# A change to a kernel

A Trainium2 kernel in raw Bass. Each change is traced through the code before it is run; then its result is given, and at the end why.

## The inputs

From the reference program:

~~~python
D_MODEL = 1024
BATCH = 1
SEQ = 256
DEPTH = 2
DEC_BATCH = 8
DEC_SEQ = 4
PAST_LEN = 1024
PAGE_SIZE = 128
HEAD_DIM = 64
MIX_W = D_MODEL
CONV_CH = MIX_W // 4
CONV_WIDTH = 31
ATTN_GROUPS = ((128, 1), (512, 4), (2048, 16))
HEADS_PER_GROUP = (MIX_W - CONV_CH) // 2 // HEAD_DIM // len(ATTN_GROUPS)
ATTN_HEADS = HEADS_PER_GROUP * len(ATTN_GROUPS)
ATTN_W = ATTN_HEADS * HEAD_DIM
ATTN_SCALE = HEAD_DIM ** -0.5
RWKV_HEADS = (MIX_W - CONV_CH - ATTN_W) // HEAD_DIM
RWKV_W = RWKV_HEADS * HEAD_DIM
LORA_DECAY = 64
LORA_AAA = 64
LORA_GATE = 128
LNX_EPS = 64e-5
ROPE_THETA = 10000.0
MEM_TOKENS = 256
XATTN_HEADS = 4
XATTN_HEAD_DIM = D_MODEL // XATTN_HEADS
D_FF = 2816
NORM_EPS = 1e-6
A_COLS = 2 * CONV_CH
B_COLS = 3 * ATTN_W
C_COLS = 3 * RWKV_W + LORA_DECAY + LORA_AAA + LORA_GATE
IN_COLS = A_COLS + B_COLS + C_COLS
F32 = jnp.float32
kernel_name = 'hymba_conv_dilated_rwkv7_macaron_step'
~~~

The reference program's inputs, by name, type and shape:

~~~text
x_prompt: float32 [1, 256, 1024]
x_sample: float32 [8, 4, 1024]
cache_conv: float32 [2, 8, 30, 256]
cache_win1_k: float32 [2, 8, 128, 2, 64]
cache_win1_v: float32 [2, 8, 128, 2, 64]
cache_win2_k: float32 [2, 8, 512, 2, 64]
cache_win2_v: float32 [2, 8, 512, 2, 64]
cache_win3_k: float32 [2, 8, 1024, 2, 64]
cache_win3_v: float32 [2, 8, 1024, 2, 64]
state_shift: float32 [2, 8, 1408]
state_wkv: float32 [2, 8, 6, 64, 64]
cache_mem_k: float32 [2, 8, 256, 4, 256]
cache_mem_v: float32 [2, 8, 256, 4, 256]
mem_prompt: float32 [1, 256, 1024]
ffn1_norm: float32 [2, 1024]
ffn1_w_gate: float32 [2, 1024, 2816]
ffn1_w_up: float32 [2, 1024, 2816]
ffn1_w_down: float32 [2, 2816, 1024]
mix_norm: float32 [2, 1024]
w_in: float32 [2, 1024, 3072]
w_out: float32 [2, 1024, 1024]
conv_w: float32 [2, 31, 256]
conv_b: float32 [2, 256]
conv_ln_g: float32 [2, 256]
conv_ln_b: float32 [2, 256]
rwkv_shift_mix: float32 [2, 1408]
rwkv_w0: float32 [2, 384]
rwkv_w_up: float32 [2, 64, 384]
rwkv_a0: float32 [2, 384]
rwkv_a_up: float32 [2, 64, 384]
rwkv_g_up: float32 [2, 128, 384]
rwkv_k_k: float32 [2, 384]
rwkv_k_a: float32 [2, 384]
rwkv_r_k: float32 [2, 6, 64]
rwkv_lnx_g: float32 [2, 384]
rwkv_lnx_b: float32 [2, 384]
xattn_norm: float32 [2, 1024]
mem_norm: float32 [2, 1024]
xattn_w_q: float32 [2, 1024, 1024]
xattn_w_kv: float32 [2, 1024, 2048]
xattn_w_o: float32 [2, 1024, 1024]
ffn2_norm: float32 [2, 1024]
ffn2_w_gate: float32 [2, 1024, 2816]
ffn2_w_up: float32 [2, 1024, 2816]
ffn2_w_down: float32 [2, 2816, 1024]
final_norm: float32 [1024]
~~~

## The kernel

This version passes the check below. Parts that the changes do not touch are left out, as marked.

~~~python
from contextlib import ExitStack
import numpy as np
import concourse.bass as bass
from concourse import mybir
F32 = mybir.dt.float32
F32R = mybir.dt.float32r
ALU = mybir.AluOpType
ACT = mybir.ActivationFunctionType
AX_X = mybir.AxisListType.X
P = 128
DEPTH, D_MODEL, D_FF = 2, 1024, 2816
TP, DEC_BATCH, DEC_SEQ = 256, 8, 4
TS = DEC_BATCH * DEC_SEQ
T = TP + TS
PAST_LEN = 1024
MEM = 256
KT = D_MODEL // P
FT = D_FF // P
HD = 64
# ... lines 20 to 22 left out
G = len(GROUPS)
CACHED = tuple(min(w, PAST_LEN) for w, _ in GROUPS)
ATTN_SCALE, X_SCALE = HD ** -0.5, 256 ** -0.5
NORM_EPS, CONV_EPS, LNX_EPS = 1e-6, 1e-5, 64e-5
# ... lines 27 to 33 stand in the diff
IN_CUT = (18, 20)
C_LO, C_G, C_K, C_R, C_V = 0, 1, 2, 5, 8
NC_TILES = 11
IN_TILES = 24
# ... lines 38 to 71 left out
for _name, _n in (("ffn1", 8), ("mix", 8), ("xattn", 8), ("mem", 8), ("ffn2", 8), ("final", 8), ("conv_w", 2 * TAPS),
                  ("conv_b", 2), ("conv_g", 2), ("conv_beta", 2), ("shift", NC_TILES), ("w0", J), ("a0", J),
                  ("k_k", J), ("k_a", J), ("r_k", J), ("lnx_g", J), ("lnx_b", J), ("state_shift", NC_TILES * 8),
                  ("lora", 2 * J * P)):
    PAR[_name] = NPAR
# ... lines 77 to 83 stand in the diff
def constants():
    c = np.zeros((P, NCON), np.float32)
    def put(name, a, rows=P):
        a = np.asarray(a, np.float32).reshape(rows, -1)
        c[:rows, CON[name]:CON[name] + a.shape[1]] = a
    i = np.arange(P)
    put("ident", np.eye(P))
    put("ones", np.ones((P, P)))
    put("heads", i[:, None] // HD == i[None] // HD)
    turn = np.zeros((P, P))
    for m in range(P):
        turn[m + 32 if m % HD < 32 else m - 32, m] = -1.0 if m % HD < 32 else 1.0
    put("turn", turn)
    half = HD // 2
    inv = np.power(np.float32(10000.0), -np.arange(half, dtype=np.float32) / np.float32(half)).astype(np.float32)
    pos = np.concatenate([np.arange(TP), np.tile(PAST_LEN + np.arange(DEC_SEQ), DEC_BATCH)]).astype(np.float32)
    ang = (inv[i % half][:, None] * pos[None]).astype(np.float32)
    put("cos", np.cos(ang))
    put("sin", np.sin(ang))
    mask = np.full((P, 2, G, TP), NEG)
    for qt in range(2):
        q = qt * P + i[:, None]
        k = np.arange(TP)[None]
        for g, (win, dil) in enumerate(GROUPS):
            mask[:, qt, g][(q >= k) & (q - k <= win) & ((q - k) % dil == 0)] = 0
    put("mask", mask)
# ... lines 110 to 116 left out
            ms[b, :, t, 0, P + DEC_SEQ * b:P + DEC_SEQ * b + t + 1] = 0
            ms[b, :, t, 1:, P + DEC_SEQ * b + t] = 0
    put("mask_s", ms.reshape(4, 2, 8, -1).transpose(1, 0, 2, 3), rows=64)
# ... lines 120 to 127 stand in the diff
    small = [level(1), level(2), level(1).T, same & (t < s), same & (t <= s), same & (t <= s)]
    put("s_masks", np.concatenate([m[:TS, :TS] for m in small], 1), rows=TS)
    put("s_batch", i[:TS, None] // DEC_SEQ == np.arange(DEC_BATCH)[None], rows=TS)
# ... lines 131 to 133 left out
    put("scan", keep)
    return c
class Line:
    def __init__(self, sem, known):
        self.sem, self.n, self.at, self.last = sem, 0, {}, None
        self.known, self.total = known if known else ({}, 1)
    def done(self, ins, name=None):
        if ins is not self.last:
            self.n += 1
            ins.then_inc(self.sem, 1)
            self.last = ins
        if name is not None:
            assert self.at.setdefault(name, self.n) == self.n, name
        return ins
    def begin_layer(self):
        self.n = 0
    def per_layer(self):
        return max((c for name, c in self.at.items() if name[0] != "final"), default=0)
    def value(self, l, name):
        return l * self.total + (self.total + (self.known.get(name, 1) if self.known else 1))
# ... lines 154 to 157 left out
def program(nc, x_in, mem_in, stream, small, consts, conv_hist, wkv_in, copies, outs, known=None):
    (y_out, conv_out, kv_out, shift_out, wkv_p_out, wkv_s_out, memk_out, memv_out) = outs
    known = known or {}
    with ExitStack() as ctx:
        def sb(name, shape):
# ... lines 163 to 169 stand in the diff
            return nc.alloc_sbuf_tensor_at(name, shape, F32R, offset=offset)
        h_mem = sb("h_mem", [P, 2, KT, T])
        h_at = nc.sbuf_base - 2 * KT * T * 4
        h, h_free = h_mem[:, 0], h_mem[:, 1]
        h_lo, h_hi = split_at("h_lo", [P, KT, T], h_at), split_at("h_hi", [P, KT, T], h_at + KT * T * 4)
        w_hi = ctx.enter_context(nc.sbuf_tensor("w_hi", [P, NW, UNIT], F32R))
        w_lo = ctx.enter_context(nc.sbuf_tensor("w_lo", [P, NW, UNIT], F32R))
# ... lines 177 to 179 left out
        halves = sb("halves", [P, 2 * J])[:]
# ... lines 181 to 184 left out
        def c(name, n, rows=P, at=0):
            return con[0:rows, CON[name] + at:CON[name] + at + n]
        ident, ones, heads = c("ident", P), c("ones", P), c("heads", P)
        top = [0]
        def take(*dims):
            n = int(np.prod(dims))
            v = arena[:, top[0]:top[0] + n]
            top[0] += n
            assert top[0] <= ARENA, top[0]
            if len(dims) == 1:
                return v
            names = "abcd"[:len(dims)]
            return v.rearrange(f"p ({' '.join(names)}) -> p {' '.join(names)}",
                               **{k: d for k, d in zip(names[1:], dims[1:])})
# ... lines 199 to 228 left out
        xs = take(NC_TILES, T)
# ... lines 230 to 233 left out
        a_p, b_p, k_p, r_p = (take(J, T) for _ in range(4))
        gz, oT = (take(J, T) for _ in range(2))
        bon = h_free[:, 0:J, :]
        turned = h_free[:, J, :]
# ... lines 238 to 244 left out
        ld, cl, w_c, w_p, w_i = (take(J, T) for _ in range(5))
        aa, kk = (take(J, T) for _ in range(2))
        k2 = xs[:, C_K:C_K + J, :]
# ... lines 248 to 261 stand in the diff
        usel, vsel = take(DEC_BATCH, P), take(DEC_BATCH, P)
        sm = take(2, 6, J * TS)
        sy = take(2, J * TS)
# ... lines 265 to 270 left out
        vtok = tok[:, 0:2, :].rearrange("p c (g d) -> p c g d", g=G)
        vtok_s = tok[:, 2, :].rearrange("p (g d) -> p g d", g=G)
        sp_ = take(2, G * TP)
        spT = take(2, G, 2, P)
        qbd = h_free[:, J + 1, 0:G * 64].rearrange("p (g c) -> p g c", g=G)
# ... lines 276 to 290 left out
        tensor_done, vector_done, scalar_done = sem("tensor_done"), sem("vector_done"), sem("scalar_done")
# ... lines 292 to 301 left out
        TL, VL, SL, PL = (Line(s, known.get(n)) for s, n in ((tensor_done, "t"), (vector_done, "v"), (scalar_done, "s"),
                                                             (pool_done, "p")))
        store_known = known.get("stores", {})
        stores = {}
        block = ctx.enter_context(nc.Block())
        @block.sync
        def _(sp):
# ... lines 309 to 314 left out
            for l in range(DEPTH):
                for n in range(NSLAB):
                    held = n - NSLOT if n >= NSLOT else n + NSLOT * (ROUNDS - (n >= REST))
                    line, name = (VL, ("lo", UNIT_OF_SLAB[held] + 1)) if held in UNIT_OF_SLAB else (TL, ("slab", held))
# ... lines 319 to 323 left out
                    if n % 5 == 4 and n // 5 < len(copies):
                        src, dst = copies[n // 5]
                        sp.dma_start(dst[l], src[l]).then_inc(copied, 16)
            sp.wait_ge(copied, 16 * 6 * DEPTH)
        @block.gpsimd
        def _(pool):
            n_stores = [0]
            def store(dst, src, name):
                pool.dma_start(dst, src).then_inc(stored, 16)
# ... lines 333 to 419 left out
        def _(pe):
# ... lines 421 to 423 left out
            for l in range(DEPTH):
                TL.begin_layer()
                free = [None] * 8
                def claim(b, released_by):
                    if free[b] is not None:
                        pe.wait_ge(*reached(l, *free[b]))
                    free[b] = released_by
# ... lines 431 to 433 left out
                def split(u, k):
                    pe.wait_ge(vector_done, VL.value(l, ("lo", u)))
# ... lines 436 to 449 left out
                def ffn(tag):
# ... lines 451 to 465 left out
                    for q in range(2 * FT):
# ... lines 467 to 472 left out
                        for d in range(4):
# ... lines 474 to 476 left out
                            s_ = slice(d * P, (d + 1) * P)
                            i = mm3(bank[b][:, 0:T], (hi[:, q % 2, s_], lo_[:, q % 2, s_]), (hid_hi[:, t, :], hid_lo[:, t, :]),
# ... lines 479 to 483 left out
                def columns(tag, first, tiles, src, src_name, banks, reader):
                    for t in tiles:
                        b = banks[t % len(banks)]
                        claim(b, reader(t))
                        hi, lo_ = split(first + t, KT)
                        for k in range(KT):
                            if t == 0:
                                pe.wait_ge(*reached(l, *src_name(k)))
                            i = mm3(bank[b][:, 0:src[0].shape[2]], (hi[:, k, :], lo_[:, k, :]), (src[0][:, k, :], src[1][:, k, :]),
# ... lines 493 to 508 left out
                for kind, rows, off, src in ((0, slice(0, 64), 0, tmp[0:64, 0, :]), (1, slice(64, P), 0, xs[64:P, C_LO, :]),
                                             (2, slice(0, P), J * P, xs[:, C_G, :])):
                    for j in range(J):
                        b = (kind * J + j) % 7
                        claim(b, (SL, ("lora", kind, j)))
                        i = mm(bank[b][:, 0:T], lora[rows, off + j * P:off + (j + 1) * P], src, start=True, stop=True)
# ... lines 515 to 521 left out
                for j in range(J):
                    claim(3 + j, (SL, ("bonus", j)))
                    pe.wait_ge(vector_done, VL.value(l, ("rkr", J - 1)))
                    TL.done(mm(bank[3 + j][:, 0:T], heads, oT[:, j, :], start=True, stop=True), ("bonus", j))
                def vt(j, ct):
                    return xs[:, C_V + j, ct * P:(ct + 1) * P] if ct < 2 else xs[:, C_V + j, TP:T]
                def tile(a, j, ct):
                    return a[:, j, ct * P:(ct + 1) * P] if ct < 2 else a[:, j, TP:T]
                def hh_rows(a, hh):
                    return a[hh * HD:(hh + 1) * HD]
                pair_of = ((a_p, b_p), (b_p, a_p), (k_p, a_p), (b_p, r_p), (k_p, r_p))
                def pair(ct, kind, banks):
                    for hh in range(2):
                        claim(banks[hh], (VL, ("pair", ct, kind, hh)))
                    for j in range(J):
                        for hh in range(2):
                            i = mm(bank[banks[hh]][:, j * P:(j + 1) * P], hh_rows(tile(pair_of[kind][0], j, ct), hh),
                                   hh_rows(tile(pair_of[kind][1], j, ct), hh), start=True, stop=True)
                            if j == J - 1:
                                TL.done(i, ("pair", ct, kind, hh))
                def token_rows(ct, kind, b):
                    claim(b, (SL, ("tok", ct, kind)))
                    for j in range(J):
# ... lines 545 to 578 stand in the diff
                    pe.wait_ge(vector_done, VL.value(l, ("pair", ct, 2, 1)))
                    if ct:
                        pe.wait_ge(vector_done, VL.value(l, ("state", 0)))
                    for j in range(J):
                        o = bank[6][:, j * P:(j + 1) * P]
                        if ct:
# ... lines 585 to 601 stand in the diff
                    claim(5, (VL, ("state", ct)))
                    pe.wait_ge(scalar_done, SL.value(l, ("u", ct)))
                    pe.wait_ge(scalar_done, SL.value(l, ("tok", ct, 1)))
                    pe.wait_ge(vector_done, VL.value(l, ("pair", ct, 4, 1)))
                    for j in range(J):
                        o = bank[4][:, j * P:(j + 1) * P]
                        if ct:
                            mm(o, st[:, j * P:(j + 1) * P], tile(r_p, j, ct), start=True, stop=False, skip_group_check=True)
                        for n in range(2):
# ... lines 611 to 621 stand in the diff
                    claim(b, (VL, ("rope", i6)))
                    pe.wait_ge(scalar_done, SL.value(l, ("in", 15 + i6)))
                    i = mm(bank[b][:, 0:T], c("turn", P), qkv[:, i6, :], start=True, stop=True)
                    TL.done(i, ("turn", i6))
# ... lines 626 to 633 stand in the diff
                    if m == 0:
                        pe.wait_ge(vector_done, VL.value(l, "k_and_r"))
                    if m < 3:
# ... lines 637 to 653 stand in the diff
                    turn(i6)
                solved(1)
                for i6 in range(3, 2 * G):
# ... lines 657 to 660 left out
                for kind, (lhs, rhs) in enumerate(((a_p, b_p), (b_p, a_p), (k_p, a_p), (b_p, r_p), (k_p, r_p))):
                    for j in range(J):
                        o = (kind * J + j) * TS
                        for hh in range(2):
                            i = mm(bank[hh][0:TS, o:o + TS], hh_rows(tile(lhs, j, 2), hh), hh_rows(tile(rhs, j, 2), hh),
# ... lines 666 to 668 left out
                for kind, src in enumerate((b_p, k_p, None)):
                    claim(2 + kind, (SL, ("tok", 2, kind)))
                    for j in range(J):
                        s_ = vt(j, 2) if src is None else tile(src, j, 2)
                        i = nc.tensor.transpose(bank[2 + kind][0:TS, j * P:(j + 1) * P], s_, ident)
                    TL.done(i, ("tok", 2, kind))
                claim(5, (SL, "s_r0"))
                pe.wait_ge(wkv_landed, 16 * l + 16)
                for j in range(J):
                    for b_ in range(DEC_BATCH):
                        col = TP + b_ * DEC_SEQ
                        for hh in range(2):
                            i = mm(bank[5][hh * HD:(hh + 1) * HD, j * TS + b_ * DEC_SEQ:j * TS + (b_ + 1) * DEC_SEQ],
                                   hh_rows(wkv_s[:, j, b_], hh), hh_rows(a_p[:, j, col:col + DEC_SEQ], hh), start=True, stop=True)
# ... lines 683 to 687 left out
                for hh in range(2):
                    for j in range(J):
                        s_ = slice(j * TS, (j + 1) * TS)
                        i = mm(bank[0][0:TS, (hh * J + j) * TS:(hh * J + j + 1) * TS], sm[0:TS, hh, 1, s_], sm[0:TS, hh, 2, s_],
# ... lines 692 to 694 left out
                for hh in range(2):
                    for j in range(J):
                        s_ = slice(j * TS, (j + 1) * TS)
                        i = mm(bank[1][0:TS, (hh * J + j) * TS:(hh * J + j + 1) * TS], sm[0:TS, hh, 0, s_], sy[0:TS, hh, s_],
# ... lines 699 to 702 left out
                pe.wait_ge(scalar_done, SL.value(l, ("tok", 2, 2)))
                for j in range(J):
                    o = bank[6][0:TS, j * P:(j + 1) * P]
                    mm(o, tmp_s[:, j * TS:(j + 1) * TS], ident, start=True, stop=False, skip_group_check=True)
                    for hh in range(2):
                        i = mm(o[:, hh * HD:(hh + 1) * HD], sm[0:TS, hh, 3, j * TS:(j + 1) * TS],
                               tok2[0:TS, 2, j * P + hh * HD:j * P + (hh + 1) * HD], start=False, stop=True,
# ... lines 710 to 714 left out
                for j in range(J):
                    for hh in range(2):
                        s_ = slice(j * P + hh * HD, j * P + (hh + 1) * HD)
                        i = mm(bank[7][0:TS, s_], sm[0:TS, hh, 2, j * TS:(j + 1) * TS], rm2[0:TS, s_], start=True, stop=True)
# ... lines 719 to 721 left out
                for j in range(J):
                    for n in range(2):
                        for hh in range(2):
                            s_ = slice(j * P + hh * HD, j * P + (hh + 1) * HD)
                            oo = bank[4][hh * HD:(hh + 1) * HD, j * TS:(j + 1) * TS]
# ... lines 727 to 735 left out
                def next_states(j):
# ... lines 737 to 739 left out
                    for n, sel_ in enumerate((usel, vsel)):
                        for hh in range(2):
                            o, s_ = bank[b][hh * HD:(hh + 1) * HD, :], slice(j * P + hh * HD, j * P + (hh + 1) * HD)
# ... lines 743 to 774 left out
                def scores(u):
                    hh, qt = divmod(u, 2)
                    n = (qt + 1) * P
                    r_ = slice(hh * HD, (hh + 1) * HD)
# ... lines 779 to 911 left out
                for n in range(4):
                    for mt in range(2):
                        claim(V_BANKS[n * 2 + mt], (SL, ("vx", n * 2 + mt)))
                    for half in range(2):
                        u = kv_unit(KT + 2 * n + half)
                        hi, lo_ = split(u, KT // 2)
                        for mt in range(2):
                            for k4 in range(KT // 2):
                                k, s_ = half * (KT // 2) + k4, slice(mt * P, (mt + 1) * P)
# ... lines 921 to 978 left out
        def _(act):
# ... lines 980 to 982 left out
            for l in range(DEPTH):
                SL.begin_layer()
                def copy(out, in_, name=None):
                    return SL.done(nc.scalar.copy(out, in_), name)
# ... lines 987 to 1036 left out
                def project(t):
# ... lines 1038 to 1045 left out
                    elif t in (12, 14):
# ... lines 1047 to 1053 left out
                SL.done(fn(tmp[:, 1, :], xs[:, C_G, :], ACT.Tanh, scale=0.5), "g_tanh")
                SL.done(fn(tmp[0:64, 0, :], xs[0:64, C_LO, :], ACT.Tanh), "lo_tanh")
                for t in range(IN_CUT[0] - 2, IN_CUT[0]):
                    project(t)
                act.wait_ge(vector_done, VL.value(l, "halves"))
                for kind in range(3):
                    for j in range(J):
# ... lines 1061 to 1064 left out
                        else:
                            SL.done(fn((ld, aa)[kind][:, j, :], bank[b][:, 0:T], ACT.Tanh, scale=0.5,
                                       bias=halves[:, kind * J + j:kind * J + j + 1]), ("lora", kind, j))
# ... lines 1068 to 1083 left out
                for j in range(J):
                    act.wait_ge(tensor_done, TL.value(l, ("bonus", j)))
                    copy(bon[:, j, :], bank[3 + j][:, 0:T], ("bonus", j))
                act.wait_ge(vector_done, VL.value(l, "primed"))
# ... lines 1088 to 1114 stand in the diff
                act.wait_ge(tensor_done, TL.value(l, "s_r0"))
                copy(tmp_s, bank[5][:, 0:J * TS], "s_r0")
                act.wait_ge(tensor_done, TL.value(l, "s_y"))
# ... lines 1118 to 1123 left out
                copy(oT[:, :, TP:T], bank[4][:, 0:J * TS].rearrange("p (j t) -> p j t", j=J), ("o", 2))
# ... lines 1125 to 1127 left out
                SL.done(fn(tmp_ln, oT, ACT.Square), "ln_sq")
                act.wait_ge(tensor_done, TL.value(l, ("conv", "var")))
                SL.done(fn(yc2[:, 0, :], bank[7][:, 0:T], ACT.Sqrt, bias=CONV_EPS, scale=1.0 / 256), "conv_std")
                for j in range(J):
                    act.wait_ge(tensor_done, TL.value(l, ("ln_var", j)))
                    SL.done(fn(tmp_ln[:, j, :], bank[(3, 5, 6)[j]][:, 0:T], ACT.Sqrt, bias=LNX_EPS, scale=1.0 / HD), ("ln_var", j))
# ... lines 1134 to 1150 left out
                for u in range(5):
                    if u < 4:
                        probs(u)
                    if u:
# ... lines 1155 to 1164 left out
                        r_ = slice(hh * HD, (hh + 1) * HD)
                        copy(h[r_, 2:2 + G, qt * P:(qt + 1) * P], bank[6 + hh][r_, 0:G * P].rearrange("p (g c) -> p g c", g=G),
# ... lines 1167 to 1189 left out
                for hh in range(2):
                    r_ = slice(hh * HD, (hh + 1) * HD)
# ... lines 1192 to 1219 left out
                def xexp(u):
                    src = bank[u // 2][:, (u % 2) * MEM:(u % 2 + 1) * MEM] if u < 8 else bank[u - 4][:, 0:MEM]
# ... lines 1222 to 1238 left out
                def sample_probs_T():
                    act.wait_ge(vector_done, VL.value(l, "pz_clear"))
                    act.wait_ge(tensor_done, TL.value(l, ("xpT", 8)))
                    for kt in range(2):
                        src = bank[6][:, kt * P:(kt + 1) * P].rearrange("p (h b t) -> p h b t", h=4, b=DEC_BATCH)
# ... lines 1244 to 1271 left out
        def _(dve):
# ... lines 1273 to 1276 left out
            cp = nc.vector.tensor_copy
            for l in range(DEPTH):
                VL.begin_layer()
                def settle():
                    dve.wait_ge(vector_done, VL.so_far(l))
# ... lines 1282 to 1345 left out
                for ch in range(2):
# ... lines 1347 to 1349 left out
                    settle()
# ... lines 1351 to 1359 left out
                D(ts(xs[:, C_G, :], tmp[:, 1, :], 0.5, 0.5, ALU.mult, ALU.add), "lo_gate")
                for j in range(J):
                    D(ts(kk[:, j, :], xs[:, C_K + j, :], pr("k_k", j), None, ALU.mult), "kk" if j == J - 1 else None)
# ... lines 1363 to 1366 left out
                D(ts(ld, ld, -HALF_DECAY, -HALF_DECAY, ALU.mult, ALU.add))
                settle()
                fl = lambda a: a.rearrange("p j t -> p (j t)")
                D(nc.vector.tensor_tensor_scan(fl(cl), c("scan", J * T), fl(ld), 0.0, ALU.mult, ALU.add))
                settle()
                for ct in range(2):
                    D(cp(mids[:, :, ct:ct + 1], cl[:, :, ct * P + 63:ct * P + 64]))
                settle()
# ... lines 1375 to 1378 left out
                settle()
# ... lines 1380 to 1384 left out
                D(ts(aa, aa, 0.5, 0.5, ALU.mult, ALU.add))
                settle()
                for j in range(J):
                    D(ts(a_p[:, j, :], aa[:, j, :], -1.0, pr("k_a", j), ALU.add, ALU.mult))
                settle()
                D(stt(k2, a_p, 1.0, k2, ALU.add, ALU.mult))
                settle()
                for j in range(J):
                    D(stt(oT[:, j, :], xs[:, C_R + j, :], pr("r_k", j), k2[:, j, :], ALU.mult, ALU.mult), ("rkr", j))
# ... lines 1394 to 1397 left out
                settle()
                D(nc.vector.reciprocal(tmp, tmp))
                settle()
                D(tt(kk, kk, tmp, ALU.mult))
                settle()
# ... lines 1403 to 1405 left out
                settle()
                D(tt(b_p, b_p, w_i, ALU.mult), "primed")
                D(tt(k_p, k2, w_i, ALU.mult))
                D(tt(r_p, xs[:, C_R:C_R + J, :], w_c, ALU.mult), "k_and_r")
                dve.wait_ge(scalar_done, SL.value(l, "w_mid"))
                D(tt(wend[:, :, 0:1], w_c[:, :, P - 1:P], wmid1, ALU.mult))
                D(cp(wend[:, :, 1:2], w_c[:, :, TP - 1:TP]))
                D(cp(wend[:, :, 2:], w_c[:, :, TP + DEC_SEQ - 1:T:DEC_SEQ]))
                settle()
                def b3(mask, n=J):
                    return mask.unsqueeze(1).to_broadcast([mask.shape[0], n, mask.shape[1]])
                def j3(a):
                    return a.rearrange("p (j s) -> p j s", j=J)
                def pair(ct, kind, banks):
# ... lines 1420 to 1446 stand in the diff
                        D(tt(st, st, bank[5][:, 0:J * P], ALU.add))
                        settle()
                    for j in range(J):
                        s_ = slice(j * P, (j + 1) * P)
                        D(stt(st[:, s_], st[:, s_] if ct else bank[5][:, s_], wend[:, j, ct:ct + 1], heads, ALU.mult, ALU.mult),
                          ("state", ct) if j == J - 1 else None)
                def rope(i6):
                    dve.wait_ge(tensor_done, TL.value(l, ("turn", i6)))
                    D(tt(turned, bank[2 + i6 % 2][:, 0:T], c("sin", T), ALU.mult), ("rope", i6))
                    D(tt(qkv[:, i6, :], qkv[:, i6, :], c("cos", T), ALU.mult))
                    settle()
# ... lines 1458 to 1470 stand in the diff
                    level(0, m)
                    if m < 3:
                        pair(0, 2 + m, (2, 3))
                    if m < len(LEVELS) - 1:
                        low_blocks(1, m + 1)
                    level(1, m)
                pair(1, 2, (2, 3))
                state(0)
                pair(1, 3, (2, 3))
                pair(1, 4, (0, 1))
# ... lines 1481 to 1483 left out
                def own(g, hh):
                    return qkv[hh * HD:(hh + 1) * HD, g, TP:T].rearrange("p (d e t) -> p e d t", e=2, t=DEC_SEQ)
                def query_rows():
# ... lines 1487 to 1489 left out
                    settle()
                    q6 = qbd.rearrange("p g (e d h t) -> p g e d h t", e=2, d=4, h=2)
                    for hh in range(2):
                        r_ = slice(hh * HD, (hh + 1) * HD)
                        for g in range(G):
                            D(cp(q6[r_, g, :, :, hh], own(g, hh)))
                        D(cp(q_own[r_, :, :, 4 * hh:4 * hh + 4], own(0, hh)))
                        D(cp(q_own[r_, :, :, 32 + 4 * hh:32 + 4 * hh + 100:33], own(1, hh)))
                        for t2 in range(2):
                            o = 160 + 4 * hh + 34 * t2
                            D(cp(q_own[r_, :, :, o:o + 2], own(2, hh)[:, :, :, 2 * t2:2 * t2 + 2]),
                              "q_rows" if (hh, t2) == (1, 1) else None)
                sm_mask = c("s_masks", 6 * TS, rows=TS).rearrange("p (k s) -> p k s", k=6)
                i32 = ident[0:TS, 0:TS]
                for hh in range(2):
# ... lines 1505 to 1507 left out
                    D(tt(so[:, 0], pv[:, 0], b3(sm_mask[:, 0]), ALU.mult))
                    D(tt(so[:, 1], pv[:, 0], b3(sm_mask[:, 1]), ALU.mult))
                    D(tt(so[:, 2:6], pv[:, 1:5], sm_mask[:, 2:6].unsqueeze(2).to_broadcast([TS, 4, J, TS]), ALU.mult), ("s_pair", hh))
                    settle()
                    D(tt(so[:, 0], so[:, 0], b3(i32), ALU.add))
                    D(tt(so[:, 2], so[:, 2], b3(i32), ALU.add), ("s_masked", hh))
                settle()
                dve.wait_ge(tensor_done, TL.value(l, "s_xinc"))
                D(tt(sm[0:TS, :, 2], sm[0:TS, :, 2], bank[1][0:TS, 0:2 * J * TS].rearrange("p (h c) -> p h c", h=2), ALU.add), "s_x")
                sel = c("s_batch", DEC_BATCH, rows=TS).unsqueeze(2).to_broadcast([TS, DEC_BATCH, P])
                def select(j):
                    s_ = slice(j * P, (j + 1) * P)
                    if j:
                        dve.wait_ge(tensor_done, TL.value(l, ("s_state", j - 1)))
                    D(tt(vsel[0:TS], b3(tok2[0:TS, 2, s_], DEC_BATCH), sel, ALU.mult))
                    dve.wait_ge(scalar_done, SL.value(l, ("u", 2)))
                    D(tt(usel[0:TS], b3(um2[0:TS, s_], DEC_BATCH), sel, ALU.mult), ("s_sel", j))
                def next_states(j):
                    dve.wait_ge(tensor_done, TL.value(l, ("s_state", j)))
                    w = wkv_s[:, j]
                    D(tt(w, w, bank[j][:, :].rearrange("p (b v) -> p b v", b=DEC_BATCH), ALU.add), ("s_state", j))
                    settle()
                    D(tt(w, w, wend[:, j, 2:].unsqueeze(2).to_broadcast([P, DEC_BATCH, HD]), ALU.mult), "wkv_s" if j == J - 1 else None)
                dve.wait_ge(scalar_done, SL.value(l, ("tok", 2, 2)))
# ... lines 1532 to 1534 left out
                for ch in range(2):
                    D(stt(ycv[:, ch, :], bank[7][:, 0:T], -1.0 / 256, ycv[:, ch, :], ALU.mult, ALU.add),
                      "conv_mean" if ch else None)
                for j in range(J):
                    dve.wait_ge(tensor_done, TL.value(l, ("ln_mu", j)))
                    D(stt(oT[:, j, :], bank[(3, 5, 6)[j]][:, 0:T], -1.0 / HD, oT[:, j, :], ALU.mult, ALU.add), ("ln_mu", j))
# ... lines 1541 to 1570 left out
                mask = c("mask", 2 * G * TP).rearrange("p (q g k) -> p q g k", q=2, g=G)
# ... lines 1572 to 1639 left out
                def row_max(hd):
                    src, u = two_units(hd)
                    dve.wait_ge(tensor_done, TL.value(l, ("xs", u.stop - 1)))
# ... lines 1643 to 1645 left out
                def weigh(hd):
                    src, u = two_units(hd)
# ... lines 1648 to 1653 left out
                dve.wait_ge(tensor_done, TL.value(l, ("xs", 7)))
# ... lines 1655 to 1689 left out
def pack_ffn(i, l, tag):
    gate, up = (i[tag + n][l].reshape(D_MODEL, FT, P) for n in ("_w_gate", "_w_up"))
    both = pack_columns(np.stack([gate, up], 2).reshape(D_MODEL, 2 * D_FF))
# ... lines 1693 to 1716 left out
    return np.stack([parts[name][n] for name, n in ORDER])
# ... lines 1718 to 1729 left out
def tokens(xp, xs_):
    both = np.concatenate([xp.reshape(TP, D_MODEL), xs_.reshape(TS, D_MODEL)], 0)
# ... lines 1732 to 1753 left out
def build(nc, arrays, known):
# ... lines 1755 to 1757 left out
    for g in (1, 2, 3):
        for n in "kv":
            size = (CACHED[g - 1] - DEC_SEQ) * P
            dst = nc.dram_tensor(f"out_win{g}{n}", (DEPTH, DEC_BATCH, size), F32, kind="ExternalOutput").ap()
# ... lines 1762 to 1792 left out
    return tuple(np.ascontiguousarray(a) for a in out)
# ... lines 1794 to 1802 left out
~~~

## The check

Each version is built for the chip and then run in the instruction-level simulator with its race detector on. The run must end, and the outputs must be finite and agree with the reference within bounds. A version can fail by a data race, a semaphore race, a deadlock, NaN or inf, wrong values, a read of memory that it has not written, or a refusal by the build. The simulator fills memory that was never written with NaN and refuses most reads of bytes that still belong to an earlier tile. The race detector takes semaphore waits and drains, with what follows from them, as order. Queue order serves between TensorE's matmuls and transposes, except in the row-tile case below; on another engine it does not order a compute instruction's write after an earlier compute instruction's read, whatever the distance. It also counts as data races, when nothing orders them, two engines on one PSUM bank and 32-partition quadrant, reads included; two matmuls from different row tiles of one tiling mode into one bank and quadrant; and two Pool instructions in which different Q7 cores both read or both write the same 16 partitions, the cores being counted from each operand's start partition. A wait on an engine's compute instruction covers its earlier compute instructions. Most reads of SBUF or PSUM bytes last written under another tensor's name are refused, padding included.

## Change 1, to the kernel above

~~~diff
--- before.py
+++ after.py
@@ -27,7 +27,8 @@
 HALF_DECAY = 0.5 * float(np.exp(-0.5))
 NEG = -1e30
 J = 3
-LEVELS = (2, 4, 8, 16, 32, 64)
+LEVELS = (2, 4, 8, 16, 32)
+HC = 2 * J * HD
 CHUNKS = 7 * 32 + 8
 K_BANKS = (1, 2, 3, 6, 0, 7)
 V_BANKS = (6, 7, 6, 7, 0, 1, 2, 3)
@@ -77,7 +78,7 @@
     NPAR += _n
 CON, NCON = {}, 0
 for _name, _n in (("ident", P), ("ones", P), ("heads", P), ("turn", P), ("cos", T), ("sin", T), ("mask", 2 * G * TP),
-                  ("mask_s", G * (P + TS)), ("level1", 2 * P), ("levels", len(LEVELS) * P), ("strict", P), ("upper", P),
+                  ("mask_s", G * (P + TS)), ("ident64", HD), ("level1", 2 * HD), ("levels", len(LEVELS) * HD), ("strict", P), ("upper", P),
                   ("s_masks", 6 * TS), ("s_batch", DEC_BATCH), ("scan", J * T)):
     CON[_name] = NCON
     NCON += _n
@@ -120,8 +121,11 @@
     t, s = i[:, None], i[None]
     def level(m):
         return (t // (2 * m) == s // (2 * m)) & (t % (2 * m) >= m) & (s % (2 * m) < m)
-    put("level1", np.concatenate([level(1), level(1).T], 1))
-    put("levels", np.concatenate([level(m) for m in LEVELS], 1))
+    def blocks(a):
+        return np.where(i[:, None] < HD, a[:, 0:HD], a[:, HD:P])
+    put("ident64", blocks(np.eye(P)))
+    put("level1", np.concatenate([blocks(level(1)), blocks(level(1).T)], 1))
+    put("levels", np.concatenate([blocks(level(m)) for m in LEVELS], 1))
     put("strict", (t < s))
     put("upper", (t <= s))
     same = (t // DEC_SEQ == s // DEC_SEQ)
@@ -163,7 +167,8 @@
             return ctx.enter_context(nc.sbuf_tensor(name, shape, F32))
         def sem(name):
             return ctx.enter_context(nc.semaphore(name))
-        bank = [ctx.enter_context(nc.psum_tensor(f"bank{i}", [P, 512], F32)) for i in range(8)]
+        banks8 = ctx.enter_context(nc.psum_tensor("bank", [P, 8, 512], F32))
+        bank = [banks8[:, i, :] for i in range(8)]
         slots = sb("slots", [P, NSLOT, SLAB])
         x = sb("x", [P, KT, T])
         def split_at(name, shape, offset):
@@ -248,14 +253,14 @@
         top[0] = base2
         tmp = take(J, T)
         top[0] = base2
-        lab0, tm0, xm0, lo0, ym0, lak, lrb, lrk = (take(2, J * P) for _ in range(8))
+        blocks0 = [take(HC) for _ in range(6)]
+        xfull = [take(2 * J, P) for _ in range(2)]
+        lak, lrb, lrk = (take(2, J * P) for _ in range(3))
         rm, um, st = (take(J * P) for _ in range(3))
         tok = take(3, J * P)
-        pairs_of = [a.rearrange("p (h c) -> p h c", h=2) for a in
-                    (xs[:, 0:8, :].rearrange("p c t -> p (c t)")[:, i * 2 * J * P:(i + 1) * 2 * J * P] for i in range(3))]
-        ym1 = h_free[:, J + 1:, :].rearrange("p c t -> p (c t)")[:, 0:2 * J * P].rearrange("p (h c) -> p h c", h=2)
-        lab, tm, xm = ([a, b] for a, b in zip((lab0, tm0, xm0), pairs_of))
-        lo, ym = [lo0, tok[:, 0:2, :]], [ym0, ym1]
+        blocks1 = [xs[:, 0:8, :].rearrange("p c t -> p (c t)")[:, i * HC:(i + 1) * HC] for i in range(6)]
+        lab, tm, xm, lo, ym, corner = zip(blocks0, blocks1)
+        toks = [tok, h_free[:, J + 1:, :].rearrange("p c t -> p (c t)").rearrange("p (k c) -> p k c", k=3)]
         wkv_s = take(J, DEC_BATCH, HD)
         ycv, prod = take(2, T), take(2, 2, T)
         top[0] = base2
@@ -545,34 +550,52 @@
                         s_ = vt(j, ct) if kind == 2 else tile((b_p, k_p)[kind], j, ct)
                         i = nc.tensor.transpose(bank[b][:, j * P:(j + 1) * P], s_, ident)
                     TL.done(i, ("tok", ct, kind))
+                def diag_pair(ct, kind, banks):
+                    for hh in range(2):
+                        claim(banks[hh], (VL, ("diag", ct, kind)))
+                    for j in range(J):
+                        lhs, rhs = (tile(a, j, ct) for a in pair_of[kind])
+                        for e in range(2):
+                            for hh in range(2):
+                                own = slice(e * HD, (e + 1) * HD)
+                                if kind == 0 and e == 1:
+                                    o = bank[banks[hh]][own, 0:HC].rearrange("p (o c) -> p o c", o=2)[:, :, j * HD:(j + 1) * HD]
+                                    r = hh_rows(rhs, hh).rearrange("p (o c) -> p o c", o=2)
+                                else:
+                                    o = bank[banks[hh]][own, (J + j) * HD:(J + j + 1) * HD]
+                                    r = hh_rows(rhs, hh)[:, own]
+                                i = mm(o, hh_rows(lhs, hh)[:, own], r, start=True, stop=True)
+                    TL.done(i, ("diag", ct, kind))
+                def block_products(b, lhs, rhs, halves):
+                    for h6 in range(2 * J):
+                        s_ = slice(h6 * HD, (h6 + 1) * HD)
+                        for r_, o_ in halves:
+                            i = mm(bank[b][o_, s_], lhs[r_, s_], rhs[r_, s_], start=True, stop=True)
+                    return i
+                top_, low_ = slice(0, HD), slice(HD, P)
+                both = ((top_, top_), (low_, low_))
                 def level_y(ct, m):
-                    for hh in range(2):
-                        b = 4 * ct + hh
-                        claim(b, (SL, ("y", ct, m, hh)))
-                        pe.wait_ge(vector_done, VL.value(l, ("lo", ct, m)))
-                        pe.wait_ge(vector_done, VL.value(l, ("x", ct, m - 1, hh) if m else ("x0", ct, hh)))
-                        for j in range(J):
-                            s_ = slice(j * P, (j + 1) * P)
-                            i = mm(bank[b][:, s_], lo[ct][:, hh, s_], xm[ct][:, hh, s_], start=True, stop=True)
-                        TL.done(i, ("y", ct, m, hh))
+                    claim(4 * ct, (SL, ("y", ct, m)))
+                    if m == 0:
+                        pe.wait_ge(scalar_done, SL.value(l, ("lab", ct)))
+                    if m < len(LEVELS):
+                        pe.wait_ge(vector_done, VL.value(l, ("lo", ct, m) if m else ("diag", ct, 0)))
+                    pe.wait_ge(vector_done, VL.value(l, ("x", ct, m - 1) if m else ("x0", ct)))
+                    if m < len(LEVELS):
+                        i = block_products(4 * ct, lo[ct], xm[ct], both)
+                    else:
+                        i = block_products(4 * ct, corner[ct], xm[ct], ((low_, top_),))
+                    TL.done(i, ("y", ct, m))
                 def level_inc(ct, m):
-                    for hh in range(2):
-                        b = 4 * ct + 2 + hh
-                        claim(b, (VL, ("x", ct, m, hh)))
-                        pe.wait_ge(scalar_done, SL.value(l, ("y", ct, m, hh)))
-                        pe.wait_ge(vector_done, VL.value(l, ("t", ct, m - 1, hh) if m else ("t0", ct, hh)))
-                        for j in range(J):
-                            s_ = slice(j * P, (j + 1) * P)
-                            i = mm(bank[b][:, s_], tm[ct][:, hh, s_], ym[ct][:, hh, s_], start=True, stop=True)
-                        TL.done(i, ("xinc", ct, m, hh))
-                        if m == len(LEVELS) - 1:
-                            continue
-                        b = 4 * ct + hh
-                        claim(b, (VL, ("t", ct, m, hh)))
-                        for j in range(J):
-                            s_ = slice(j * P, (j + 1) * P)
-                            i = mm(bank[b][:, s_], ym[ct][:, hh, s_], tm[ct][:, hh, s_], start=True, stop=True)
-                        TL.done(i, ("tinc", ct, m, hh))
+                    last = m == len(LEVELS)
+                    claim(4 * ct + 1, (SL, ("xfull", ct)) if last else (VL, ("x", ct, m)))
+                    pe.wait_ge(scalar_done, SL.value(l, ("y", ct, m)))
+                    pe.wait_ge(vector_done, VL.value(l, ("t", ct, m - 1) if m else ("t0", ct)))
+                    TL.done(block_products(4 * ct + 1, tm[ct], ym[ct], both[:1] if last else both), ("xinc", ct, m))
+                    if last:
+                        return
+                    claim(6 + ct, (VL, ("t", ct, m)))
+                    TL.done(block_products(6 + ct, ym[ct], tm[ct], both[:1] if m == len(LEVELS) - 1 else both), ("tinc", ct, m))
                 def right_sides(ct):
                     claim(6, (SL, ("r", ct)))
                     pe.wait_ge(scalar_done, SL.value(l, ("tok", ct, 2)))
@@ -585,17 +608,17 @@
                             mm(o, tile(a_p, j, ct), st[:, j * P:(j + 1) * P], start=True, stop=False, skip_group_check=True)
                         for hh in range(2):
                             i = mm(o[:, hh * HD:(hh + 1) * HD], lak[:, hh, j * P:(j + 1) * P],
-                                   tok[:, 2, j * P + hh * HD:j * P + (hh + 1) * HD], start=ct == 0, stop=True,
+                                   toks[ct][:, 2, j * P + hh * HD:j * P + (hh + 1) * HD], start=ct == 0, stop=True,
                                    skip_group_check=True)
                     TL.done(i, ("r", ct))
                 def solved(ct):
                     claim(7, (SL, ("u", ct)))
                     pe.wait_ge(scalar_done, SL.value(l, ("r", ct)))
-                    pe.wait_ge(vector_done, VL.value(l, ("x", ct, len(LEVELS) - 1, 1)))
+                    pe.wait_ge(scalar_done, SL.value(l, ("xfull", ct)))
                     for j in range(J):
                         for hh in range(2):
                             s_ = slice(j * P + hh * HD, j * P + (hh + 1) * HD)
-                            i = mm(bank[7][:, s_], xm[ct][:, hh, j * P:(j + 1) * P], rm[:, s_], start=True, stop=True)
+                            i = mm(bank[7][:, s_], xfull[ct][:, hh * J + j, :], rm[:, s_], start=True, stop=True)
                     TL.done(i, ("u", ct))
                 def outputs_and_state(ct):
                     claim(4, (SL, ("o", ct)))
@@ -611,11 +634,11 @@
                             for hh in range(2):
                                 s_ = slice(j * P + hh * HD, j * P + (hh + 1) * HD)
                                 oo = bank[4][hh * HD:(hh + 1) * HD, j * P:(j + 1) * P]
-                                mm(oo, tok[:, 2, s_] if n else um[:, s_], (lrk if n else lrb)[:, hh, j * P:(j + 1) * P],
+                                mm(oo, toks[ct][:, 2, s_] if n else um[:, s_], (lrk if n else lrb)[:, hh, j * P:(j + 1) * P],
                                    start=ct == 0 and n == 0, stop=n == 1, skip_group_check=True)
                         s_ = slice(j * P, (j + 1) * P)
-                        mm(bank[5][:, s_], tok[:, 0, s_], um[:, s_], start=True, stop=False)
-                        i = mm(bank[5][:, s_], tok[:, 1, s_], tok[:, 2, s_], start=False, stop=True)
+                        mm(bank[5][:, s_], toks[ct][:, 0, s_], um[:, s_], start=True, stop=False)
+                        i = mm(bank[5][:, s_], toks[ct][:, 1, s_], toks[ct][:, 2, s_], start=False, stop=True)
                     TL.done(i, ("o_state", ct))
                 def turn(i6):
                     b = 2 + i6 % 2
@@ -626,8 +649,8 @@
                 pe.wait_ge(vector_done, VL.value(l, "primed"))
                 for ct in range(2):
                     for kind in range(2):
-                        pair(ct, kind, (4 * ct + 2 * kind, 4 * ct + 2 * kind + 1))
-                for m in range(len(LEVELS)):
+                        diag_pair(ct, kind, (4 * ct + 2 * kind, 4 * ct + 2 * kind + 1))
+                for m in range(len(LEVELS) + 1):
                     level_y(0, m)
                     level_y(1, m)
                     level_inc(0, m)
@@ -637,17 +660,19 @@
                         pair(0, 2 + m, (2, 3))
                     elif m == 3:
                         token_rows(0, 2, 2)
+                        token_rows(0, 0, 3)
+                    elif m == 4:
+                        token_rows(0, 1, 2)
+                    else:
+                        right_sides(0)
                     level_inc(1, m)
-                token_rows(0, 0, 0)
-                token_rows(0, 1, 1)
-                right_sides(0)
+                solved(0)
+                token_rows(1, 2, 0)
                 pair(1, 2, (2, 3))
-                solved(0)
                 outputs_and_state(0)
-                token_rows(1, 2, 0)
+                token_rows(1, 0, 7)
                 pair(1, 3, (2, 3))
                 pair(1, 4, (0, 1))
-                token_rows(1, 0, 7)
                 token_rows(1, 1, 2)
                 right_sides(1)
                 for i6 in range(3):
@@ -1088,27 +1113,59 @@
                 act.dma_start(wkv_s, wkv_in[l]).then_inc(wkv_landed, 16)
                 def token_rows(ct, kind, b):
                     act.wait_ge(tensor_done, TL.value(l, ("tok", ct, kind)))
-                    copy(tok[:, kind], bank[b][:, 0:J * P], ("tok", ct, kind))
+                    copy(toks[ct][:, kind], bank[b][:, 0:J * P], ("tok", ct, kind))
+                for ct in range(2):
+                    b = 4 * ct
+                    act.wait_ge(tensor_done, TL.value(l, ("diag", ct, 0)))
+                    copy(lab[ct].rearrange("p (h c) -> p h c", h=2), banks8[:, b:b + 2, HC // 2:HC])
+                    copy(corner[ct][HD:P].rearrange("p (h c) -> p h c", h=2), banks8[HD:P, b:b + 2, 0:HC // 2], ("lab", ct))
+                def level_y(ct, m):
+                    r_ = slice(0, P) if m < len(LEVELS) else slice(0, HD)
+                    act.wait_ge(tensor_done, TL.value(l, ("y", ct, m)))
+                    copy(ym[ct][r_], bank[4 * ct][r_, 0:HC], ("y", ct, m))
+                def heads6(a):
+                    return a.rearrange("p (h c) -> p h c", h=2 * J)
+                def own_blocks(ct):
+                    act.wait_ge(vector_done, VL.value(l, ("x", ct, len(LEVELS) - 1)))
+                    for e in range(2):
+                        own = slice(e * HD, (e + 1) * HD)
+                        copy(xfull[ct][own, :, own], heads6(xm[ct])[own])
+                def last_block(ct):
+                    act.wait_ge(tensor_done, TL.value(l, ("xinc", ct, len(LEVELS))))
+                    copy(xfull[ct][0:HD, :, HD:P], heads6(bank[4 * ct + 1][0:HD, 0:HC]), ("xfull", ct))
+                def right_sides(ct):
+                    act.wait_ge(tensor_done, TL.value(l, ("r", ct)))
+                    copy(rm, bank[6][:, 0:J * P], ("r", ct))
+                def solved(ct):
+                    act.wait_ge(tensor_done, TL.value(l, ("u", ct)))
+                    copy(um, bank[7][:, 0:J * P], ("u", ct))
+                def outputs(ct):
+                    act.wait_ge(tensor_done, TL.value(l, ("o_state", ct)))
+                    copy(oT[:, :, ct * P:(ct + 1) * P], bank[4][:, 0:J * P].rearrange("p (j t) -> p j t", j=J), ("o", ct))
                 for m in range(len(LEVELS)):
-                    for ct in range(2):
-                        for hh in range(2):
-                            act.wait_ge(tensor_done, TL.value(l, ("y", ct, m, hh)))
-                            copy(ym[ct][:, hh], bank[4 * ct + hh][:, 0:J * P], ("y", ct, m, hh))
+                    level_y(0, m)
+                    level_y(1, m)
                     if m == 3:
                         token_rows(0, 2, 2)
-                token_rows(0, 0, 0)
-                token_rows(0, 1, 1)
-                for ct in range(2):
-                    if ct:
-                        token_rows(1, 2, 0)
-                        token_rows(1, 0, 7)
-                        token_rows(1, 1, 2)
-                    act.wait_ge(tensor_done, TL.value(l, ("r", ct)))
-                    copy(rm, bank[6][:, 0:J * P], ("r", ct))
-                    act.wait_ge(tensor_done, TL.value(l, ("u", ct)))
-                    copy(um, bank[7][:, 0:J * P], ("u", ct))
-                    act.wait_ge(tensor_done, TL.value(l, ("o_state", ct)))
-                    copy(oT[:, :, ct * P:(ct + 1) * P], bank[4][:, 0:J * P].rearrange("p (j t) -> p j t", j=J), ("o", ct))
+                        token_rows(0, 0, 3)
+                    elif m == 4:
+                        token_rows(0, 1, 2)
+                level_y(0, len(LEVELS))
+                act.wait_ge(vector_done, VL.value(l, "zeroed"))
+                own_blocks(0)
+                level_y(1, len(LEVELS))
+                last_block(0)
+                right_sides(0)
+                own_blocks(1)
+                last_block(1)
+                solved(0)
+                token_rows(1, 2, 0)
+                outputs(0)
+                token_rows(1, 0, 7)
+                token_rows(1, 1, 2)
+                right_sides(1)
+                solved(1)
+                outputs(1)
                 for kind in range(3):
                     act.wait_ge(tensor_done, TL.value(l, ("tok", 2, kind)))
                     copy(tok2[0:TS, kind], bank[2 + kind][0:TS, 0:J * P], ("tok", 2, kind))
@@ -1420,27 +1477,37 @@
                     for hh in range(2):
                         src = j3(bank[banks[hh]][:, 0:J * P])
                         dve.wait_ge(tensor_done, TL.value(l, ("pair", ct, kind, hh)))
-                        if kind == 0:
-                            D(cp(lab[ct][:, hh], bank[banks[hh]][:, 0:J * P]))
-                            D(tt(j3(tm[ct][:, hh]), src, b3(c("level1", P)), ALU.mult), ("pair", ct, kind, hh))
-                        elif kind == 1:
-                            D(tt(j3(xm[ct][:, hh]), src, b3(c("level1", P, at=P)), ALU.mult), ("pair", ct, kind, hh))
-                        else:
-                            D(tt(j3((lak, lrb, lrk)[kind - 2][:, hh]), src, b3(c("strict" if kind == 2 else "upper", P)), ALU.mult),
-                              ("pair", ct, kind, hh))
+                        D(tt(j3((lak, lrb, lrk)[kind - 2][:, hh]), src, b3(c("strict" if kind == 2 else "upper", P)), ALU.mult),
+                          ("pair", ct, kind, hh))
+                def h6(a):
+                    return a.rearrange("p (h s) -> p h s", h=2 * J)
+                def own_blocks(b):
+                    return banks8[:, b:b + 2, HC // 2:HC].rearrange("p h (j s) -> p h j s", j=J)
+                def hj(a):
+                    return a.rearrange("p (h j s) -> p h j s", h=2, j=J)
+                def every_head(mask):
+                    return mask.unsqueeze(1).unsqueeze(1).to_broadcast([P, 2, J, HD])
+                def first_level(ct):
+                    b = 4 * ct
+                    dve.wait_ge(tensor_done, TL.value(l, ("diag", ct, 0)))
+                    D(tt(hj(tm[ct]), own_blocks(b), every_head(c("level1", HD)), ALU.mult))
+                    D(tt(hj(lo[ct]), own_blocks(b), every_head(c("levels", HD)), ALU.mult), ("diag", ct, 0))
+                    dve.wait_ge(tensor_done, TL.value(l, ("diag", ct, 1)))
+                    D(tt(hj(xm[ct]), own_blocks(b + 2), every_head(c("level1", HD, at=HD)), ALU.mult), ("diag", ct, 1))
+                    settle()
+                    D(tt(h6(xm[ct]), h6(xm[ct]), b3(c("ident64", HD), 2 * J), ALU.add), ("x0", ct))
+                    D(tt(h6(tm[ct]), h6(tm[ct]), b3(c("ident64", HD), 2 * J), ALU.add), ("t0", ct))
                 def low_blocks(ct, m):
-                    lab6, lo6 = (a[ct].rearrange("p h (j s) -> p (h j) s", j=J) for a in (lab, lo))
-                    if m:
-                        dve.wait_ge(tensor_done, TL.value(l, ("y", ct, m - 1, 1)))
-                    D(tt(lo6, lab6, b3(c("levels", P, at=m * P), 2 * J), ALU.mult), ("lo", ct, m))
+                    if m == 1:
+                        dve.wait_ge(scalar_done, SL.value(l, ("lab", ct)))
+                    dve.wait_ge(tensor_done, TL.value(l, ("y", ct, m - 1)))
+                    D(tt(h6(lo[ct]), h6(lab[ct]), b3(c("levels", HD, at=m * HD), 2 * J), ALU.mult), ("lo", ct, m))
                 def level(ct, m):
-                    for hh in range(2):
-                        dve.wait_ge(tensor_done, TL.value(l, ("xinc", ct, m, hh)))
-                        D(tt(xm[ct][:, hh], xm[ct][:, hh], bank[4 * ct + 2 + hh][:, 0:J * P], ALU.add), ("x", ct, m, hh))
-                    for hh in range(2):
-                        if m < len(LEVELS) - 1:
-                            dve.wait_ge(tensor_done, TL.value(l, ("tinc", ct, m, hh)))
-                            D(tt(tm[ct][:, hh], tm[ct][:, hh], bank[4 * ct + hh][:, 0:J * P], ALU.add), ("t", ct, m, hh))
+                    dve.wait_ge(tensor_done, TL.value(l, ("xinc", ct, m)))
+                    D(tt(xm[ct], xm[ct], bank[4 * ct + 1][:, 0:HC], ALU.add), ("x", ct, m))
+                    r_ = slice(0, HD) if m == len(LEVELS) - 1 else slice(0, P)
+                    dve.wait_ge(tensor_done, TL.value(l, ("tinc", ct, m)))
+                    D(tt(tm[ct][r_], tm[ct][r_], bank[6 + ct][r_, 0:HC], ALU.add), ("t", ct, m))
                 def state(ct):
                     dve.wait_ge(tensor_done, TL.value(l, ("o_state", ct)))
                     if ct:
@@ -1458,13 +1525,9 @@
                     D(tt(qkv[:, i6, :], qkv[:, i6, :], turned, ALU.add), "roped" if i6 == 2 * G - 1 else None)
                     settle()
                 for ct in range(2):
-                    for kind in range(2):
-                        pair(ct, kind, (4 * ct + 2 * kind, 4 * ct + 2 * kind + 1))
-                    settle()
-                    for hh in range(2):
-                        D(tt(j3(tm[ct][:, hh]), j3(tm[ct][:, hh]), b3(ident), ALU.add), ("t0", ct, hh))
-                        D(tt(j3(xm[ct][:, hh]), j3(xm[ct][:, hh]), b3(ident), ALU.add), ("x0", ct, hh))
-                    low_blocks(ct, 0)
+                    first_level(ct)
+                for ct in range(2):
+                    D(nc.vector.memset(xfull[ct][HD:P, :, 0:HD], 0.0), "zeroed" if ct else None)
                 for m in range(len(LEVELS)):
                     if m < len(LEVELS) - 1:
                         low_blocks(0, m + 1)
~~~

### Trace

1. The hunks, in order.
- LEVELS drops 64, and HC = 2*3*64 = 384 is new.
- The CON table gains ident64, and level1 and levels become 64 wide.
- constants() builds them with blocks().
- One PSUM tensor `banks8` [P,8,512] replaces eight tensors.
- The arena gets six HC blocks and two xfull; chunk 1 blocks lie on xs[:, 0:8], and toks[1] on h_free.
- PE: diag_pair, block_products, level_y, level_inc, right_sides, solved, state products, and the main order.
- ACT: lab and corner copies, single y copies, own_blocks, last_block, and a new order.
- DVE: first_level, low_blocks, level, xfull memset.

2. Space. The old arena part was 8*768 = 6144 words. The new one is 6*384 + 2*768 + 3*768 = 2304 + 1536 + 2304 = 6144, so it is unchanged. Chunk 1 uses 6*384 = 2304 words, which is 8*288, exactly xs tiles 0 to 7. toks[1] uses h_free tiles 4 to 7, 4*288 = 1152 = 3*384. The shapes close.

3. Do the block products mix row tiles in one bank and quadrant? `both = ((top_, top_), (low_, low_))` sends rows 0-63 to partitions 0-63 and rows 64-127 to 64-127. Row tile 0 stays in quadrants 0,1 and row tile 64 in quadrants 2,3. In diag_pair the bank is chosen by hh, and hh is also the row half, so each bank sees one row tile. The final corner product `((low_, top_),)` enters quadrants 0,1 from row tile 64, but `claim(4 * ct, ...)` first waits on ("y", ct, 4), an ACT copy that itself waited for the earlier matmul. That closes.

4. Operand shapes for diag_pair, kind 0, e = 1, j = 0: the output is bank[64:128, 0:384] split into two runs of 192, with columns 0:64 of each, so N = 128. The rhs is [64, 2, 64]. For j = 2 the columns are 128:192 and 320:384, the second being the own block at (J+j)*64 = 320. The corner is therefore at 0:192 and the own blocks at 192:384, as the copies `HC // 2:HC` and `0:HC // 2` expect. Legal.

5. PE at level 0: level_y(0,0) claims bank 0, whose release is VL ("diag",0,0), and also waits on SL ("lab",0). Writes into banks 0 and 1 therefore come after both readers. level_inc claims bank 1 after that on the same queue, and bank 6 from diag_pair(1,1), released by VL ("diag",1,1). PE against the readers closes.

6. Now the two readers against each other. ACT, ct = 0: `act.wait_ge(tensor_done, TL.value(l, ("diag", ct, 0)))`, then `copy(lab[ct]..., banks8[:, b:b + 2, HC // 2:HC])` and the corner copy, reading banks 0 and 1. DVE, ct = 0: `dve.wait_ge(tensor_done, TL.value(l, ("diag", ct, 0)))`, then two `tt` reading `own_blocks(b)`, which is also `banks8[:, b:b + 2, HC // 2:HC]`. Same banks, all four quadrants.
Does anything order them? ACT's preceding wait is "primed", which DVE increments before first_level. DVE waits on ("lab", ct) only in low_blocks at m == 1, after its reads. ACT waits on no ("diag", ct, 0) of VL. Both engines are released by one and the same tensor_done increment.
The Trainium skill's PSUM page says a ScalarE read beside a VectorE read of one bank and quadrant raises PSUM_COLLISION and returns wrong data. The check counts reads too. The replaced code did both reads on DVE: `D(cp(lab[ct][:, hh], ...))` followed by the masked multiply. This pair is unordered on every schedule.

7. The same for ct = 1, banks 4 and 5: ACT waits on diag (1,0) only, and DVE reaches first_level(1) after first_level(0). Again nothing links them.

8. A second question: ACT now writes chunk 1 blocks in xs. corner[1] is blocks1[5], columns 1920 to 2303, which is xs tile 6 from column 192 and tile 7. C_R = 5, so tiles 5 to 7 are read by `D(tt(r_p, xs[:, C_R:C_R + J, :], w_c, ALU.mult), "k_and_r")`, issued after "primed". ACT's corner[1] copy waits on "primed" and TL ("diag",1,0). PE's diag pairs follow only `VL.value(l, "primed")`; its "k_and_r" wait stands at m == 0, after them. So the ACT write to rows 64-127 of r is not ordered after the DVE read either: a second race, in SBUF. lab[1] (columns 0 to 383) lies on tiles 0 and 1, not on r.

9. Remaining places. The xfull memset on DVE fills partitions 64-127, columns 0:64; own_blocks fills the two diagonal blocks and last_block the upper right, so all four are written before solved(), which waits on ("xfull", ct). ACT waits on "zeroed" first. ("xfull",1) comes after ACT's own_blocks(1), which waits on ("x",1,4).
The claim chain for bank 2 runs pair(0,2..4), the tokens at m = 3, then the kind 1 tokens at m = 4, each released by its reader.
In the last trip m = 5, right_sides(0) claims bank 6 from ("t",0,4), and after the loop solved(0) claims bank 7 from ("t",1,4); both precede ACT's solved copy. ACT's order follows PE's: y(0,5), y(1,5), xinc(0,5), r(0), xinc(1,5), u(0). right_sides(0) on PE is issued before level_inc(1,5) and waits on ("tok",0,2) and ("pair",0,2,1), both already produced. No cycle appears.

10. Level masks: with m up to 32 inside 64-wide blocks, the corner step joins the two halves. Since corner[HD:P] holds the (low, top) block as lhsT, ym becomes corner.T times X_low, and tm top then multiplies it. The algebra is consistent with the dropped level 64.

11. Weighing: the earliest fault met is the pair of unordered reads of banks 0 and 1 by ACT and DVE in step 6, certain for the detector; the corner[1] write over r in step 8 is a race of the same class. No build refusal or deadlock shows in the printed lines. The forecast is a data race, first as a PSUM bank conflict.

Verdict before the run: it fails with a data race (chance of passing: 4 in 100).

### Result

The version failed with a data race.

~~~text
PsumBankConflict: PSUM bank conflict (core 0): DVE READ(bank) and the earlier Activation READ(bank) both use PSUM bank 0, partitions 0-31, and nothing orders them: the earlier instruction is Activation instruction #227 and engine DVE is only synchronized with Activation instructions through #221.
Prior Instruction I-15084 : ACT TensorCopy wait:S[tensor_done]>=487 out=[dt.float32@arena_set+12198:[[23910, 128], [1, 384]]] in=[dt.float32@bank_set+192:[[4096, 128], [512, 2], [1, 192]]]  update:S[scalar_done]++1
Current Instruction I-17771 : DVE TensorTensor wait:S[tensor_done]>=487 out=[dt.float32@arena_set+12582:[[23910, 128], [1, 384]]] in=[dt.float32@bank_set+192:[[4096, 128], [512, 2], [1, 192]], dt.float32@con_set+3168:[[4936, 128], [0, 2], [0, 3], [1, 64]]] op=AluOpType.mult  update:S[vector_done]++1
~~~

## Trying a fix

Step 6 found it. Activation instruction #227, the `lab` copy, and DVE's `own_blocks` multiply both wait only for tensor_done 487 and read bank 0. A repair can order the two readers; waiting in ACT for `("diag", ct, 0)` on `vector_done` also covers steps 7 and 8.

~~~diff
--- before.py
+++ after.py
@@ -1118,4 +1118,5 @@
                     b = 4 * ct
                     act.wait_ge(tensor_done, TL.value(l, ("diag", ct, 0)))
+                    act.wait_ge(vector_done, VL.value(l, ("diag", ct, 0)))
                     copy(lab[ct].rearrange("p (h c) -> p h c", h=2), banks8[:, b:b + 2, HC // 2:HC])
                     copy(corner[ct][HD:P].rearrange("p (h c) -> p h c", h=2), banks8[HD:P, b:b + 2, 0:HC // 2], ("lab", ct))
~~~

ACT now reads banks 0 and 1, or 4 and 5, after DVE's two multiplies, and `level_y` already holds PE for `("lab", ct)`. The wait also follows `"k_and_r"`, so `corner[1]` overwrites r afterwards. `first_level` waits for nothing from ACT, so no cycle arises, and no count or space changes. The remaining risk is a hidden fault in the rewritten order or in left-out users of `h_free`. Chance of passing: 82 in 100.

The patched version passed the check.

The run confirms that the added wait clears the reported conflict and that no further fault shows; it was not made on a chip. The wait cures the fault: ACT and DVE no longer overlap in reading banks 0 and 1, or 4 and 5, and the rest of the change stands. The `tensor_done` wait kept above it is now redundant, since DVE's `("diag", ct, 0)` already follows that count. The race over `corner[1]` was not tested alone.

## Why change 1 failed

Two engines on one PSUM bank and quadrant need an order even when both only read, and a shared wait on the producer supplies none. That reads count comes from the check's text and the message. The Trainium skill's PSUM page supports it: ScalarE and VectorE reads overlapping in one bank and quadrant raised PSUM_COLLISION on trn2 and mostly returned wrong data. Before the change both reads stood on DVE, so only one engine read the bank. On a chip the fault would show only where the two reads overlap in time; it was not run there.

The trace in hindsight. The forecast was right. Step 6 decided it: both readers are released by "one and the same tensor_done increment".

Step 7's twin on banks 4 and 5, and step 8's `corner[1]` write over r, are not in the message and were not run alone. Step 8's arithmetic holds: 5*384 = 1920, and tile 6 starts at 1728, so the block begins at its column 192. The patched version has neither fault: ACT's new wait on VL ("diag", 1, 0) also covers the earlier `"k_and_r"` read on DVE.

To carry over. When a copy out of PSUM moves from VectorE to ScalarE while VectorE still reads that bank in the same 32-partition quadrant, look for waits that order one reader after the other, directly or through another engine; a shared wait on the matmul does not order them, and read against read counts as a conflict.
